# A change to a kernel

A Trainium2 kernel in Tile. Each change is traced through the code before it is run; then its result is given, and at the end why.

## The inputs

From the reference program:

~~~python
D_MODEL = 1024
BATCH = 1
SEQ = 1024
DEPTH = 2
N_A_LAYERS = (DEPTH + 1) // 2
N_B_LAYERS = DEPTH - N_A_LAYERS
HEAD_DIM = 64
N_HEADS = D_MODEL // HEAD_DIM
N_KV = 4
GQA_R = N_HEADS // N_KV
KV_DIM = N_KV * HEAD_DIM
NUM_BUCKETS = 32
MAX_DISTANCE = 2048
CMP_BLOCK = 32
CMP_STRIDE = 16
CMP_HIDDEN = 256
SEL_BLOCK = 64
SEL_TOPN = 8
SEL_Q_CHUNK = 16
FORCE_BONUS = 100.0
WIN = 256
BAND_BLOCK = 128
DILATIONS = ((128, 1), (512, 4), (2048, 16))
N_DIL = len(DILATIONS)
FFN_HIDDEN = -(-8 * D_MODEL // (3 * 256)) * 256
RMS_EPS = 1e-6
NEG_INF = -1e30
A_IN_DIM = D_MODEL + 6 * KV_DIM + 3 * N_HEADS
B_Q_DIM = N_DIL * D_MODEL
SHARED_KV_DIM = N_DIL * 2 * KV_DIM
kernel_name = "yoco_nsa_dilated_hybrid"
_drawn_inputs = setup_inputs
def setup_inputs(seed: int = 0) -> dict:
    key = jax.random.key(seed)
    ks = jax.random.split(key, 20)
    f32 = jnp.float32
    nrm = lambda k, shape, s: s * jax.random.normal(k, shape, f32)
    w = lambda k, shape, fan_in: jax.random.normal(k, shape, f32) * fan_in ** -0.5
    gain = lambda k, shape: 1.0 + 0.05 * jax.random.normal(k, shape, f32)
    cmp_in = CMP_BLOCK * HEAD_DIM
    return {
        "x": jax.random.normal(ks[0], (BATCH, SEQ, D_MODEL), f32),
        "rel_bias": nrm(ks[1], (NUM_BUCKETS, N_HEADS), 0.5),
        "norm_mix": gain(ks[2], (DEPTH, D_MODEL)),
        "norm_ffn": gain(ks[3], (DEPTH, D_MODEL)),
        "a_w_in": w(ks[4], (N_A_LAYERS, D_MODEL, A_IN_DIM), D_MODEL),
        "a_b_gate": nrm(ks[5], (N_A_LAYERS, 3 * N_HEADS), 0.1),
        "a_pe_k": nrm(ks[6], (N_A_LAYERS, CMP_BLOCK, HEAD_DIM), 0.1),
        "a_w1_k": w(ks[7], (N_A_LAYERS, cmp_in, CMP_HIDDEN), cmp_in),
        "a_w2_k": w(ks[8], (N_A_LAYERS, CMP_HIDDEN, HEAD_DIM), CMP_HIDDEN),
        "a_pe_v": nrm(ks[9], (N_A_LAYERS, CMP_BLOCK, HEAD_DIM), 0.1),
        "a_w1_v": w(ks[10], (N_A_LAYERS, cmp_in, CMP_HIDDEN), cmp_in),
        "a_w2_v": w(ks[11], (N_A_LAYERS, CMP_HIDDEN, HEAD_DIM), CMP_HIDDEN),
        "a_w_out": w(ks[12], (N_A_LAYERS, D_MODEL, D_MODEL), D_MODEL),
        "kv_norm": gain(ks[13], (D_MODEL,)),
        "kv_w": w(ks[14], (D_MODEL, SHARED_KV_DIM), D_MODEL),
        "b_w_q": w(ks[15], (N_B_LAYERS, D_MODEL, B_Q_DIM), D_MODEL),
        "b_w_out": w(ks[16], (N_B_LAYERS, D_MODEL, D_MODEL), D_MODEL),
        "ffn_w_up": w(ks[17], (DEPTH, D_MODEL, 2 * FFN_HIDDEN), D_MODEL),
        "ffn_w_down": w(ks[18], (DEPTH, FFN_HIDDEN, D_MODEL), FFN_HIDDEN),
        "final_norm": gain(ks[19], (D_MODEL,)),
    }
def setup_inputs(seed=0):
    import zlib
    import numpy as np
    out = dict(_drawn_inputs(seed))
    spreads = {}
    factors = {'norm_mix': 3.182, 'a_b_gate': 5.109, 'a_pe_k': 8.0, 'kv_norm': 5.706}
    for name, (base, spread) in spreads.items():
        noise = np.random.default_rng([zlib.crc32(name.encode()), seed]).standard_normal(out[name].shape)
        drawn = base * np.exp(spread * noise) if base else spread * noise
        out[name] = __import__('jax').numpy.asarray(drawn.astype(out[name].dtype))
    for name, factor in factors.items():
        out[name] = (out[name] * factor).astype(out[name].dtype)
    return out
~~~

## The kernel

This version passes the check below. Parts that the changes do not touch are left out, as marked.

~~~python
import math
from contextlib import ExitStack, contextmanager
import numpy as np
import concourse.bass as bass
import concourse.tile as tile
from concourse import mybir
from concourse._compat import with_exitstack
F32 = mybir.dt.float32
F32R = mybir.dt.float32r
BF = mybir.dt.bfloat16
AF = mybir.ActivationFunctionType
OP = mybir.AluOpType
# ... lines 13 to 25 left out
BANKS = dict(mm=6, cmp0=1, cmp1=1, s=3, pt=3, o=2)
# ... lines 27 to 40 left out
def shape_constants():
    c = {}
    c["ident"] = np.eye(128, dtype=np.float32)
# ... lines 44 to 70 left out
    def tile(self, shape, dtype, name, bufs=1):
        n = math.prod(shape[1:])
        if n % 128 == 0:
            return self.even.tile(shape, dtype, name=name, bufs=bufs)
        self.odd[name] = bufs * -(-n // 8)
        return self.rest.tile(shape, dtype, name=name, bufs=bufs)
# ... lines 77 to 80 left out
class Tokens:
    def __init__(self, halves):
        self.halves = halves
    def __getitem__(self, key):
        p, t, *rest = key
        if isinstance(t, slice):
            h = t.start // 4
            return self.halves[h][(p, slice(t.start - 4 * h, t.stop - 4 * h), *rest)]
# ... lines 89 to 94 left out
    def tile(self):
        k = self.i % len(self.slots)
        self.i += 1
        return self.slots[k].tile(self.shape, self.dtype, name=f"{self.tag}{k}", bufs=1)
@with_exitstack
def trunk(ctx, tc, I, out):
# ... lines 101 to 110 left out
    psum = {}
    def open_banks(*names):
        c = ExitStack()
        psum.clear()
        for ns in names:
            psum.update(dict.fromkeys(ns, pool(c, "p" + ns[0], space=PS)))
        return c
    def bank(name):
        return psum[name].tile([128, 512], F32, name=name, bufs=BANKS.get(name, 1))
# ... lines 120 to 122 left out
    ident = cst.tile([128, 128], F32, name="ident")
    nc.sync.dma_start(ident, I["ident"])
# ... lines 125 to 171 left out
    def keep(ps, n, t, prev=None):
# ... lines 173 to 175 left out
    def mm3(ps, lhs, rhs, first, last, shared=False):
        (lh, ll), (rh, rl) = lhs, rhs
        nc.tensor.matmul(ps, lh, rh, start=first, stop=False, skip_group_check=bool(shared))
        nc.tensor.matmul(ps, lh, rl, start=False, stop=False, skip_group_check=bool(shared))
        return nc.tensor.matmul(ps, ll, rh, start=False, stop=last, skip_group_check=bool(shared))
# ... lines 181 to 191 left out
    def norm_to_hT(p, xget, gains, hH, hL, t0, n, wait=None):
# ... lines 193 to 199 left out
        for k in range(KC):
            pt = bank("mm")
            for i in range(n):
                mm = nc.tensor.transpose(pt[:, i * 128:(i + 1) * 128], xs[i][:, k * 128:(k + 1) * 128], ident)
            tk = slice(t0 * 128, (t0 + n) * 128)
            prev = split(hH[k][:, tk], hL[k][:, tk], pt[:, :n * 128], gains[:, k:k + 1])
# ... lines 206 to 211 left out
    def proj_T(w, hT, evac, parts=((0, 512), (512, S))):
        (wh, wl), (hH, hL) = w, hT
        for lo, hi in parts:
            ps = bank("mm")[:, :hi - lo]
            tk = slice(lo, hi)
# ... lines 217 to 219 left out
    def tok_proj(ws, n, hT, tokens, evac, tiles=range(NT)):
        hH, hL = hT
        for t in tiles:
            ps = bank("mm")
# ... lines 224 to 236 left out
    natural = lambda t: slice(t * 128, (t + 1) * 128)
# ... lines 238 to 241 left out
    s2 = dram.tile([H, 128 * (W2 + 1)], F32, name="s2")
    def skew(t, h, pitch, off, n, rows=128):
        a = t[:]
        return bass.AP(tensor=a.tensor, offset=a.offset + h * a.ap[0][0] + off, ap=[[pitch, rows], [1, n]])
    def bias_rows(p):
        rb = p.tile([33, H], F32, name="rb")
        nc.vector.memset(rb, 1.0)
        nc.gpsimd.dma_start(rb[0:32], I["rel_bias"])
        parts = []
        for lo in range(0, NL, 512):
            n = min(512, NL - lo)
            oh = p.tile([33, 512], F32, name="oh", bufs=4)
            nc.sync.dma_start(oh[:, :n], I["onehot"][:, lo:lo + n])
            parts.append((lo, n, oh))
        def make():
            R = p.tile([H, NL], F32, name="R")
            for i, (lo, n, oh) in enumerate(parts):
                ps = bank(f"cmp{i % 2}")
                nc.tensor.matmul(ps[:H, :n], rb, oh[:, :n], start=True, stop=True)
                nc.vector.tensor_copy(R[:, lo:lo + n], ps[:H, :n])
            nc.gpsimd.dma_start(sR, R)
        return make
    def bias_skewed(t, lo, n, pitch, h, prev):
        a, r = t[:], sR[:]
        dst = bass.AP(tensor=a.tensor, offset=a.offset + h * a.ap[0][0], ap=[[pitch, 128], [a.ap[0][0], 2], [1, n]])
        src = bass.AP(tensor=r.tensor, offset=r.offset + h * NL + lo, ap=[[0, 128], [NL, 2], [1, n]])
        with after(prev):
            nc.sync.dma_start(dst, src)
    def load_k(dst, src):
        nc.sync.dma_start(f32(dst[0:64]), src)
        nc.sync.dma_start(f32(dst[64:128]), src)
    def turned(p, heads, copy, n=128):
        ps = bank("pt")
        for i, h in enumerate(heads):
            prev = nc.tensor.transpose(ps[:, i * 128:(i + 1) * 128], h, ident)
        w = len(heads) * 128
        t = p.tile([128, 512], F32, name="pT", bufs=pt_bufs[0])
        if n < 128:
            copy(t[:, :len(heads) * n].rearrange("p (h q) -> p h q", q=n),
                 ps[:, :w].rearrange("p (h q) -> p h q", q=128)[:, :, 128 - n:])
        else:
            copy(t[:, :w], ps[:, :w])
        return t, prev
    class Turns:
        def __init__(self, parts):
            self.parts, self.i = parts, 0
        def __call__(self):
            self.i += 1
            return self.parts[(self.i - 1) % len(self.parts)]
    copies, pt_bufs = [0], [5]
    def turn_blocks(p, Ps, vs, late=()):
        ops = []
        for b, v in enumerate(vs):
            copies[0] += 1
            n = 64 if b in late else 128
            t, prev = turned(p, [Ps[hp][:, e, b * 128:(b + 1) * 128] for e in range(2) for hp in range(2)],
                             (nc.scalar.copy, nc.vector.tensor_copy)[copies[0] % 2], n)
            ops.append((v, t[:, :2 * n], t[:, 2 * n:4 * n]))
        return ops, prev
    def chained(parts, prev, behind=None):
        for k, (po, ops) in enumerate(parts):
            for i, (v, *ts) in enumerate(ops):
                with after(prev), after(behind if k == i == 0 else None):
                    for e, t in enumerate(ts):
                        n = t.shape[-1] // 2
                        dst = po[64 * e:64 * e + 64, :256].rearrange("p (c q) -> p c q", c=2)[:, :, 128 - n:]
                        mm = nc.tensor.matmul(dst, v, t.rearrange("p (c q) -> p c q", c=2), start=i == 0,
                                              stop=i == len(ops) - 1, skip_group_check=True)
                prev = mm
        return prev
    def values(p, po, Ps, vs, first, last, behind=None, more=None):
        nb = len(vs)
        ends = [nb * (i + 1) // -(-nb // 3) for i in range(-(-nb // 3))]
        for lo, hi in zip([0] + ends, ends):
            ts = []
            for b in range(lo, hi):
                copies[0] += 1
                t, prev = turned(p, [Ps[hp][:, e, b * 128:(b + 1) * 128] for e in range(2) for hp in range(2)],
                                 (nc.scalar.copy, nc.vector.tensor_copy)[copies[0] % 2])
# ... lines 321 to 331 left out
    def pipelined(jobs, lag=1):
        waiting = []
        for j in jobs:
            waiting.append(j())
            while len(waiting) > (lag[0] if isinstance(lag, list) else lag):
                waiting.pop(0)()
# ... lines 338 to 357 left out
    with ExitStack() as c:
# ... lines 359 to 404 left out
        def evac_v(i):
            def f(t, ps):
                vt = sv.tile([128, G, DH], F32, name="vt", bufs=2)
                nc.scalar.copy(vt, ps[:, :256].rearrange("p (g d) -> p g d", d=DH))
# ... lines 409 to 412 left out
        with ExitStack() as c2:
# ... lines 414 to 421 left out
            fill = bank("cmp0")
# ... lines 423 to 439 left out
        with after(on_pool[0]):
            g_mix.append(gain("gmix1", I["norm_mix"][1]))
            g_ffn.extend(gain(f"gffn{i}", I["norm_ffn"][i]) for i in range(2))
            g_kv = gain("gkv", I["kv_norm"])
        cp = pool(cctx, "pc")
        def compress(i, kc2, weights):
# ... lines 446 to 451 left out
            ps = [bank(f"cmp{hd}")[:, :256] for hd in range(2)]
            for q in range(4):
                wh, wl = weights.load(I[w1][0][q * 512:(q + 1) * 512, :], 4, 256)
                for r in range(4):
# ... lines 456 to 461 left out
                    for hd in range(2):
                        hs = slice(hd * 128, (hd + 1) * 128)
# ... lines 464 to 469 left out
            ps2 = bank("cmp0")[:, :256]
# ... lines 471 to 480 left out
            else:
                nc.gpsimd.memset(vc, 0.0)
                for u in range(2):
                    own = slice(64 * u, 64 * u + 64)
# ... lines 485 to 514 left out
        def store_blockind():
            for a in range(2):
                cols = slice(a * 512, (a + 1) * 512)
# ... lines 518 to 520 left out
                nc.scalar.copy(t[:16], raw)
# ... lines 522 to 583 left out
        def load_bias(g, a, heads=range(4)):
# ... lines 585 to 587 left out
            for hh in heads:
# ... lines 589 to 593 left out
                    nc.gpsimd.affine_select(w_, t_[:, 128:512], pattern=[[1, 384]], compare_op=OP.is_ge, fill=BIG,
                                            base=-1, channel_multiplier=-1)
                    grp["TW", g, hh] = w_
                    nc.gpsimd.tensor_copy(C[:, hh, 31:63], every)
                else:
                    nc.gpsimd.tensor_copy(C[:, hh, :31], every[:, 1:])
                grp["T", g, a, hh] = t_
        def load_ks(g):
            K = grp["K", g] = [rKs.tile() for _ in range(2)]
            load_k(K[0], kS[0, g, 0])
            nc.sync.dma_start(f32(K[1][0:64]), kS[0, g, 1])
            nc.sync.dma_start(f32(K[1][64:80]), bS)
        def load_kf(g):
            grp["KF", g] = rKf.tile()
            load_k(grp["KF", g], kS[0, g, 1][:, 0:512])
        def load_kw(i):
            if i >= len(units):
                return
            g, t = units[i]
            k0 = max(t - 2, 0) * 128
            K = grp["KW", g, t] = [rKw.tile() for _ in range(2)]
            n = max((t + 1) * 128 - k0, 192)
            for z in range(2):
                nc.sync.dma_start(f32(K[z][:, :DH]), f32(kcs[z][:, g, :]))
                load_k(K[z][:, DH:DH + n], kS[1, g, z][:, k0:k0 + n])
        def load_v(i, g, a):
            t_ = grp["V", i, g, a] = (rVs if i == 0 else rVw[a]).tile()
            nc.sync.dma_start(t_, vS[i, 4 * a:4 * a + 4, :, g, :].rearrange("t p d -> p t d"))
        pcs = [kP.tile([128, 4, 64], F32, name=f"pc{i}") for i in range(3)]
        units = [(g, t) for g in range(G) for t in range(NT)]
        po_, blocks_, weights = {}, {}, {}
        first_banks = Turns(("cmp0", "cmp1"))
        score_bank = lambda: psum["s"].tile([128, 512], F32, name="s", bufs=4) if "s" in psum else bank(first_banks())
        gt = lambda g, t, br, h0, n: gates[:, t, 12 * g + 3 * h0 + br:12 * g + 3 * (h0 + n):3]
        tok = lambda t: slice(t * 128, (t + 1) * 128)
        def query(g, t, hh):
            return grp["Q", g, t // 4, hh][:, tok(t % 4)]
        def exponentials(P, n, mm, gate):
            sm = kP.tile([128, 2], F32, name="sm", bufs=8)
            for e in range(2):
                nc.scalar.activation(P[:, e, :n], P[:, e, :n], AF.Exp, bias=mm[:, e:e + 1], scale=-1.0,
                                     accum_out=sm[:, e:e + 1])
            nc.vector.reciprocal(sm, sm)
            for e in range(2):
                nc.gpsimd.tensor_scalar(P[:, e, :n], P[:, e, :n], sm[:, e:e + 1], gate(e), op0=OP.mult, op1=OP.mult)
        def near_scores(g, t, hp):
            C, K = grp["C", g], grp["KW", g, t]
            n = 128 * min(t + 1, 3)
            w = max(DH + n, 256)
            pc, pv, mx, nv = block_tiles(g, t) if hp == 0 else blocks_[g, t]
            P = weights[2, hp] = rP.tile()
            mm = kP.tile([128, 2], F32, name="m", bufs=8)
            for e in range(2):
                hh = 2 * hp + e
                q = query(g, t, hh)
                ps = score_bank()
                for z in range(2):
                    nc.tensor.matmul(ps[:, :w], q, K[z][:, :w], start=z == 0, stop=z == 1)
                nc.vector.tensor_tensor_reduce(out=P[:, e, :n], in0=ps[:, DH:DH + n], in1=grp["TW", g, hh][:, 384 - n:],
                                               scale=1.0, scalar=3e38, op0=OP.add, op1=OP.min, accum_out=mm[:, e:e + 1])
                nc.vector.tensor_tensor_reduce(out=pc[:, hh, :nv], in0=ps[:, :nv],
                                               in1=C[:, hh, 56 - 8 * t:56 - 8 * t + nv], scale=1.0, scalar=3e38,
                                               op0=OP.add, op1=OP.min, accum_out=mx[:, hh:hh + 1])
            exponentials(P, n, mm, lambda e: gt(g, t, 2, 2 * hp + e, 1))
            if hp == 1:
# ... lines 659 to 667 left out
        def block_weights(g, t):
            pc, pv, mx, nv = blocks_[g, t]
            dn = kP.tile([128, 4], F32, name="cd", bufs=3)
            for hh in range(4):
                nc.scalar.activation(pc[:, hh, :nv], pc[:, hh, :nv], AF.Exp, bias=mx[:, hh:hh + 1], scale=-1.0,
                                     accum_out=dn[:, hh:hh + 1])
            nc.vector.tensor_scalar(dn, dn, 1e-30, None, op0=OP.max)
            nc.vector.reciprocal(dn, dn)
            if t == 0:
                nc.vector.tensor_scalar(dn, dn, crow, None, op0=OP.mult)
            dg = kP.tile([128, 4], F32, name="dg", bufs=3)
            nc.vector.tensor_mul(dg, dn, gt(g, t, 0, 0, 4))
            if t >= 4:
                pn = wk.tile([128, 4, 64], F32, name="pn", bufs=2)
                nc.gpsimd.tensor_mul(pn[:, :, :nv], pv, dn[:].unsqueeze(2).to_broadcast([128, 4, nv]))
            nc.gpsimd.tensor_mul(pv, pv, dg[:].unsqueeze(2).to_broadcast([128, 4, nv]))
            if t >= 4:
                a4 = wk.tile([128, 68], F32, name="a4", bufs=2)
                nc.gpsimd.memset(a4, 0.0)
                nc.vector.tensor_reduce(a4[:, 1:1 + nv], pn[:, :, :nv].rearrange("p h n -> p n h"), axis=AX.X,
                                        op=OP.add)
                sc = wk.tile([128, 16], F32, name="sc", bufs=2)
                nc.vector.tensor_reduce(sc, a4[:, 1:65].rearrange("p (j i) -> p j i", i=4), axis=AX.X, op=OP.add)
                nc.vector.tensor_add(sc, sc, a4[:, 0:64].rearrange("p (j i) -> p j i", i=4)[:, :, 0])
                nc.vector.tensor_add(sc, sc, force[:, t, :])
                m8 = wk.tile([128, 8], F32, name="m8", bufs=2)
                nc.vector.max(out=m8, in_=sc)
                s2_ = wk.tile([128, 16], F32, name="s2", bufs=2)
                nc.vector.match_replace(out=s2_, in_to_replace=m8, in_values=sc, imm_value=-3e38)
                mk = wk.tile([128, 16], F32, name="mk", bufs=2)
                nc.vector.tensor_scalar(mk, s2_, -2e38, BIG, op0=OP.is_gt, op1=OP.mult)
                grp["mask", g, t] = mk
        def block_mask(g, t):
            if t >= 4:
                mt = bank("pt")
                nc.tensor.transpose(mt[:16, :128], grp["mask", g, t], ident)
                nc.scalar.copy(grp["QM", g][64:80, :, tok(t - 4)],
                               mt[:16, :128].unsqueeze(1).to_broadcast([16, 4, 128]))
        def near_values(g, t):
            pc = blocks_[g, t][0]
            pT, _ = turned(wk, [pc[:, 2 * c:2 * c + 2, :] for c in range(2)], nc.vector.tensor_copy)
            po = po_[g, t] = outs()
            k0 = max(t - 2, 0)
            ends[0] = values(wk, po, grp["P2", g, t], [grp["V", 1, g, b // 4][:, b % 4, :] for b in range(k0, t + 1)],
                             True, False, ends[0], (vc[:, g, :64], vc[:, g, 64:], pT[:, :256], pT[:, :256]))
        def far_scores(g, t, hp):
            n = 128 * (t + 1)
            P = weights[1, hp] = wk.tile([128, 2, 1024], F32, name="P1", bufs=4)
            mm = kP.tile([128, 2], F32, name="m", bufs=8)
            masked = t >= 4
            kh, kl = grp["K", g]
            if not masked:
                kl = grp["KF", g]
            cuts = [(0, n - 512, 0), (n - 512, n, 1)] if n > 512 else [(0, n, 1)]
            mp = wk.tile([128, 2, 2], F32, name="mp", bufs=4) if len(cuts) == 2 else None
            for e in range(2):
                hh = 2 * hp + e
                q = query(g, t, hh)
                for i, (lo, hi, a) in enumerate(cuts):
                    ps = score_bank()
                    rw = hi - lo
                    ks = slice(lo, lo + max(rw, 256))
                    nr = 80 if masked else 128
                    ql = grp["QM", g][:, hh, tok(t - 4)] if masked else q
                    nc.tensor.matmul(ps[:, :max(rw, 256)], q, kh[:, ks], start=True, stop=False)
                    nc.tensor.matmul(ps[:, :max(rw, 256)], ql[:nr], kl[:nr, ks], start=False, stop=True)
                    nc.vector.tensor_tensor_reduce(
# ... lines 735 to 764 left out
                    load_q(g + 1, 0)
                elif t == 6:
                    load_kf(g + 1)
                    load_v(1, g + 1, 0)
        load_q(0, 0)
        load_kw(0)
        load_bias(0, 1)
        for i in (1, 2):
            load_kw(i)
        load_ks(0)
        load_kf(0)
        load_v(1, 0, 0)
        load_v(0, 0, 0)
        steps = dict(a=lambda u: near_scores(*u, 0), b=lambda u: near_scores(*u, 1), c=lambda u: block_weights(*u),
                     m=lambda u: block_mask(*u), f=lambda u: far_scores(*u, 0), g=lambda u: far_scores(*u, 1),
                     n=lambda u: near_values(*u), v=lambda u: far_values(*u))
        def turn(i):
            if 0 <= i < len(units):
                loads(*units[i])
            if i >= 0:
                load_kw(i + 3)
            for what, d in [('a', 2), ('m', 0), ('f', 0), ('v', -1), ('b', 2), ('c', 2), ('n', 0), ('g', 0)]:
                if 0 <= i + d < len(units):
                    steps[what](units[i + d])
        proj_q(6)
        for i in range(-2, 0):
            turn(i)
        proj_q(7)
    hctx.close()
    banks_ctx.close()
    oT = pool(oT_ctx, "oTa", "right").tile([128, KC, S], F32, name="oT")
    with ExitStack() as c:
        kB = pool(c, "aB")
        wk = pool(c, "aw")
        c.push(open_banks(("s",), ("pt",), ("o",)))
        for r, n in ((rKs, 2), (rVs, 1), (rT, 8), (rW, 4), (rC, 1)):
            r.slots += [kB] * n
        rP.slots += [wk] * 2
        rM = Ring("QM", [128, 4, 512], F32R, [(kB, 1)])
        force = kB.tile([128, NT, 16], F32, name="force")
        nc.sync.dma_start(force, I["force"])
        o_ = psum["o"].tile([128, 512], F32, name="o", bufs=1)
        outs, ends = Turns([o_[:, :256], o_[:, 256:]]), [None]
        for i in range(0, len(units) + 1):
            turn(i)
    kctx.close()
    actx.close()
    class Pairs:
        def __init__(self, p, n, tag="", ready=()):
            self.p, self.n, self.tag, self.ready = p, n, tag, list(ready)
        def tiles(self):
            if self.ready:
                return self.ready.pop(0)
            return [self.p.tile([128, 512], F32R, name=n_ + self.tag, bufs=self.n) for n_ in ("ph", "pl")]
        def __call__(self, src, eng=None):
            h, l = self.tiles()
            self.high = nc.scalar.activation(h, src, AF.Copy)
            self.last = (eng or nc.vector).tensor_sub(l, src, f32(h))
            return h, l
    def part(t, i):
        return t[0][:, i * 128:(i + 1) * 128], t[1][:, i * 128:(i + 1) * 128]
    def staged(steps):
        run = None
        for prep in steps:
# ... lines 829 to 833 left out
    def rows_steps(spare, pairs, tmp, blocks, xr):
        X, tA, tB = [], [], []
        n = len(blocks)
        def step(ops, onX, where, sums=None, whole=False, eng=(None, None)):
# ... lines 838 to 841 left out
            def prep():
                ready = [operands(0)]
                def run():
                    banks = X if onX else [bank(spare[t % len(spare)]) for t in range(4)]
                    if onX == 1:
                        X.extend(bank(f"dx{t}") for t in range(4))
# ... lines 848 to 862 left out
            tB.append(tmp("b", i))
            nc.gpsimd.tensor_add(tA[i], a21, a22)
            nc.gpsimd.tensor_sub(tB[i], b12, b11)
            nc.gpsimd.tensor_sub(a21, a11, a21)
            nc.gpsimd.tensor_sub(b12, b22, b12)
        def sums2(i, a, b):
            (a11, a21, a12, a22), (b11, b12, b21, b22) = a, b
            nc.gpsimd.tensor_sub(tA[i], tA[i], a11)
            nc.gpsimd.tensor_sub(tB[i], b22, tB[i])
            nc.gpsimd.tensor_sub(a12, a12, tA[i])
            nc.gpsimd.tensor_sub(b21, b21, tB[i])
        P = nc.gpsimd if n > 1 else None
        A = lambda j: lambda i: blocks[i][0][j]
        B = lambda j: lambda i: blocks[i][1][j]
        T = lambda i: tA[i], lambda i: tB[i]
        return [step((A(0), B(0)), 1, [(0, 0)]),
                step((A(2), B(2)), 0, [(0, 0)]),
                step(T, 0, [(1, 1), (0, 1)], sums1),
                step(T, 2, [(0, 1)], sums2),
                step((A(2), B(3)), 0, [(0, 1)]),
                step((A(1), B(1)), 2, [(1, 1)], eng=(None, P)),
                step((A(3), B(2)), 2, [(1, 0)], whole=True, eng=(P, None))]
    class Blocks:
        def __init__(self):
            self.ops = {}
        def add(self, p, names):
            for n in names:
                self.ops[n] = [tuple(p.tile([128, 512], F32R, name=f"{n}{z}{i}") for z in "hl") for i in range(4)]
        def turned(self, name, rows):
            pts = [bank(self.banks()) for _ in range(4)]
            for j in range(4):
                for i in range(4):
                    nc.tensor.transpose(pts[i][:, j * 128:(j + 1) * 128], rows[j][:, i * 128:(i + 1) * 128], ident)
            for i in range(4):
                self.high = split(*self.ops[name][i], pts[i])
            if name == "B11":
                self.high11 = self.high
        def half(self, xr, hf, banks, xn, junk=None, sums=None, added=None, more=None, late=False):
            lo, hi = slice(0, 512), slice(512, 1024)
            junk = junk or xn
            def squares():
                ss = cst.tile([128, 8], F32, name="nss2", bufs=2)
                for j in range(4):
                    for h in range(2):
                        nc.scalar.activation(junk[h][j], xr[:, 4 * hf + j, h * 512:(h + 1) * 512], AF.Square,
                                             accum_out=ss[:, 4 * h + j:4 * h + j + 1])
                return ss
            def scaled(ss):
                rs = ss[:, 0:4]
                nc.vector.tensor_add(rs, rs, ss[:, 4:8])
                root = nc.scalar.activation(rs, rs, AF.Sqrt, bias=eps, scale=1.0 / D)
                nc.vector.reciprocal(rs, rs)
                if hf == 0:
                    self.root = root
                    nrs = cst.tile([128, 4], F32, name="nrs", bufs=2)
                    nc.scalar.activation(nrs, rs, AF.Copy, scale=-1.0)
                for j in range(4):
                    xt = xr[:, 4 * hf + j, :]
                    nc.vector.tensor_scalar(xn[0][j], xt[:, lo], rs[:, j:j + 1], None, op0=OP.mult)
                    with after(self.high if hf == 1 else None):
                        nc.scalar.activation(xn[1][j], xt[:, hi], AF.Copy, scale=rs[:, j:j + 1])
                    if hf == 0:
                        self.rs.append(rs[:, j:j + 1])
                        self.nrs.append(nrs[:, j:j + 1])
            def ahead():
# ... lines 928 to 982 left out
    def cols_steps(banks, order, pairs, tmp, ops, load, done, view=lambda x: x, eng=None):
        st = {}
        nx, ny1, ny2 = banks
        held = lambda n, name: st.setdefault(n, bank(name)) if n not in st else st[n]
        def blk(b, a, name, first, prev=None):
# ... lines 988 to 1002 left out
        def m2():
            a = pairs(st["W"][1], eng)
            def run():
                y = bank(ny1)
# ... lines 1007 to 1058 left out
    def out_steps(spare, pairs, tmp, blocks, right, xr, added):
# ... lines 1060 to 1063 left out
        def step(left, name, group, first, where, sums=None, whole=False):
# ... lines 1065 to 1074 left out
            def prep():
                ready = [operands(0)]
                def run():
                    if whole:
                        ready.extend(operands(i) for i in range(1, n))
# ... lines 1080 to 1082 left out
                    if first:
                        held[group] = [bank((f"dx{t}", spare[t])[group]) for t in range(4)]
# ... lines 1085 to 1108 left out
    def out_proj(layer, pw, pp, p, xr, oT, w, x_src, norm, added):
        sums = [pw.tile([128, 512], F32, name=f"ta{i}") for i in range(4)]
        pairs, made = Pairs(pp, 6), Pairs(p, 5)
        raw = {}
        def load(name, parts=range(4)):
            r, c = dict(B11=(0, 0), B21=(1, 0), B22=(1, 1), T1=(0, 0), T3=(0, 1), T4=(1, 0), T2=(1, 1))[name]
            cols = slice(c * 512, (c + 1) * 512)
# ... lines 1116 to 1122 left out
        def rows(ts):
# ... lines 1124 to 1128 left out
        rows(range(4))
        load("T1", range(1, 4))
        rows(range(4, NT))
        for name in ("T2", "B22", "T3", "T4"):
            load(name)
        lo, hi = slice(0, 512), slice(512, 1024)
# ... lines 1135 to 1138 left out
    def ffn(p, scratch, B, xr, layer, added):
# ... lines 1140 to 1162 left out
        def hidden(j, u):
            def ahead(f):
                if j == 1:
                    raw[2].clear()
# ... lines 1167 to 1186 left out
            def m4(f=steps[5][1]):
                if j == 0:
                    raw[1].clear()
# ... lines 1190 to 1195 left out
        def down_steps(j, u):
            st = {}
            def first():
# ... lines 1199 to 1203 left out
                st["s"].insert(4, st["s"].pop(5))
# ... lines 1205 to 1210 left out
        seq, prev, pairs_of = [], [], {}
# ... lines 1212 to 1222 left out
        def then(prep, f):
            def both():
# ... lines 1225 to 1229 left out
            return both
        for j in range(0, NJ, 2):
# ... lines 1232 to 1252 left out
            if j == 2:
                steps.insert(0, prev.pop(0))
            for i, f in enumerate(steps, j == 2):
                seq.append(f)
                if i % 2 and prev:
                    seq.append(prev.pop(0))
# ... lines 1259 to 1262 left out
        def last(after, norm):
# ... lines 1264 to 1268 left out
            for hf in range(2):
# ... lines 1270 to 1273 left out
                for ts in ((0, 1), (2,), (3,)) if hf == 0 else ((0,), (1,), (2,), (3,)):
                    if ts == (2,) and run is not None:
                        rest = run()
                    accs = {(t, c): bank(banks()) for t in ts for c in range(2)}
# ... lines 1278 to 1299 left out
    def dense(layer, w, x_src, oT, tail, near, far):
        lo, hi = slice(0, 512), slice(512, 1024)
# ... lines 1302 to 1328 left out
    def project_B(c, B, xr, scratch):
# ... lines 1330 to 1381 left out
        def tokens_out(n):
            i = jobs[n][1]
            got = {}
            def done(a, r, C):
# ... lines 1386 to 1392 left out
                for t in range(NT):
# ... lines 1394 to 1401 left out
                    pt = bank(banks())
                    for s in range(2):
                        nc.tensor.transpose(pt[:, s * 128:(s + 1) * 128], cols(got[s, hf]), ident)
                    vt = vts()
                    nc.scalar.copy(vt, pt[:, :256])
# ... lines 1407 to 1428 left out
                           lambda: raw[n], done, view_of(n))
            def third(f=s[2][1]):
                if 0 < n < len(jobs) - 1:
                    load(n + 1)
                return f()
            s[2] = s[2][0], third
            return s
        hidden_done = B.ops["m3"]
        with waiting(hidden_done):
            load(0)
            load(1)
        rows = [[xr[:, 4 + t, h * 512:(h + 1) * 512] for t in range(4)] for h in range(2)]
        sums = scratch[10:13] + [own("nr")]
        norm = B.half(xr, 1, ("dx0", "dx1", "dx2", "dx3"), rows,
                      ([own("s2"), own("d1"), own("c"), own("s2")], [own("d1"), own("c"), own("s2"), own("d1")]), sums, late=True)
        def behind(f):
            with waiting(hidden_done):
                return f()
        held_back = lambda ss: [(n, lambda f=f: behind(f)) for n, f in ss]
        fs = [f for _, f in held_back(steps(1))]
        seq, end = B.first_steps(held_back(steps(0)), norm, fs[:2]) + fs[2:5], fs[5:]
        for n in range(2, len(jobs)):
            fs = [f for _, f in steps(n)]
            seq += fs[:2] + end + fs[2:5]
            end = fs[5:]
        staged(seq + end)
    dense(0, I["a_w_out"][0], x_in, oT, (begin_B, project_B), "left", "right")
    oT_ctx.close()
    oT_ctx, bctx = ExitStack(), ExitStack()
    oT = pool(oT_ctx, "oTb", "left").tile([128, KC, S], F32, name="oTb")
    bC, bA = pool(bctx, "bC", "right"), pool(bctx, "bA", "right")
    pt_bufs[0] = 6
    with ExitStack() as c:
        wk = pool(c, "bw")
        bB = pool(c, "bB")
        c.push(open_banks(("s",), ("pt",), ("o",)))
        crows = [bB.tile([128, S], F32R, name=f"crow{i}") for i in range(2)]
        rs_f = wk.tile([128, 512], F32, name="mrow", bufs=1)[:].rearrange("p (q n) -> p q n", n=128)
        rowsel = bB.tile([128, 4, 128], F32R, name="rowsel")
        rQ = [Ring(f"Q{i}", [128, S], F32R, [(bB if i == 0 else bA, 4)]) for i in range(3)]
        rK = [Ring(f"K{i}", [128, S], F32 if i == 2 else F32R, [(bB if i == 0 else bA, 2)]) for i in range(3)]
        rV = [Ring(f"V{i}", [128, NT, DH], F32, [(bB if i == 0 else bA, 1)]) for i in range(3)]
        rT0 = Ring("T0", [128, 256], F32, [(bC, 5)])
        rT12 = Ring("T12", [128, 384], F32, [(bA, 4), (bB, 4)])
        grp = {}
        def load_first():
            T = {}
            for i in (1, 2):
                T[i] = grp[i, 0] = [rQ[i].tile() for _ in range(4)], [rK[i].tile() for _ in range(3 - i)], rV[i].tile()
            vloads = []
            for lo, hi in ((0, 256), (256, 512), (512, 1024)):
                for i in (1, 2):
                    Q, K, V = T[i]
                    for hh in range(4):
                        nc.sync.dma_start(f32(Q[hh][:, lo:hi]), qB[i, hh][:, lo:hi])
                    if hi > 512 and i == 1:
                        continue
                    ks = slice(2 * lo, 2 * hi) if i == 1 else slice(lo + 128 * (lo > 0), min(hi + 128, S))
                    for z in range(len(K)):
                        for b in range(2):
                            dst = K[z][b * 64:(b + 1) * 64, ks]
                            nc.sync.dma_start(f32(dst) if i == 1 else dst, kBs[i, 0, z][:, ks])
                    vs = slice(ks.start // 128, ks.stop // 128)
                    vloads.append(lambda V=V, i=i, vs=vs: nc.sync.dma_start(
# ... lines 1493 to 1505 left out
                        load_k(k, kBs[i, g, z])
            nc.sync.dma_start(V, vBs[i, :, :, g, :].rearrange("t p d -> p t d"))
            grp[i, g] = Q, K, V
        def load_T12(g, e):
            T = []
            for hh in range(4):
                t_ = rT12.tile()
                nc.sync.dma_start(t_[:, :256], skew(s1, 4 * g + hh, W1, 255 - e, 256))
                bias_load = nc.sync.dma_start(t_[:, 256:], skew(s2, 4 * g + hh, W2, 127, 128))
                T.append(t_)
            grp["T12", g, e] = T
            if (g, e) == (2, 0):
                for store in last_stores:
                    tc.add_manual_dep(store.ins, bias_load.ins.name, mybir.DependencyInfo(
                        mybir.DependencyClass.Sync, mybir.DependencyReason.DATA), reason="order")
        def load_T0(g):
            T = []
            for hh in range(4):
                t_ = rT0.tile()
                nc.sync.dma_start(t_, skew(sA, 4 * g + hh, WA, 127 + 768, 256))
                nc.gpsimd.affine_select(t_, t_, pattern=[[1, 256]], compare_op=OP.is_ge, fill=BIG,
                                        base=0, channel_multiplier=-1)
                T.append(t_)
            grp["T0", g] = T
        weights = [None, None]
        o_ = psum["o"].tile([128, 512], F32, name="o", bufs=1)
        outs, behind, held = Turns([o_[:, :256], o_[:, 256:]]), [None], []
        def unit(key, hp, stats, slot, score, bias, n, blocks, dst, late=()):
            P = weights[hp] = wk.tile([128, 2, 384], F32, name="P", bufs=6)
            both = list(weights)
            for e in range(2):
                hh = 2 * hp + e
                ps = psum["s"].tile([128, 512], F32, name="s", bufs=4)
                score(ps, hh)
                nc.vector.tensor_tensor_reduce(out=P[:, e, :n], in0=ps[:, :n], in1=bias(hh), scale=1.0,
                                               scalar=3e38, op0=OP.add, op1=OP.min,
                                               accum_out=stats[:, slot, hh:hh + 1])
            for e in range(2):
                hh = 2 * hp + e
                nc.scalar.activation(P[:, e, :n], P[:, e, :n], AF.Exp, bias=stats[:, slot, hh:hh + 1], scale=-1.0,
                                     accum_out=stats[:, slot, 4 + hh:5 + hh])
            def back():
                if hp == 0:
                    return
                ops, prev = turn_blocks(wk, both, blocks, late)
                held.append((dst, outs(), ops[::-1]))
                if len(held) == 2:
                    behind[0] = chained([h[1:] for h in held[::-1]], prev, behind[0])
                    for d, po, _ in held[::-1]:
                        nc.vector.tensor_copy(d, po[:, :256].rearrange("p (c q) -> p c q", q=128))
                    held.clear()
            return back
        def wide_job(g, r, hp):
            (Q1, K1, V1), (Q2, K2, V2) = grp[1, g], grp[2, g]
            def score(ps, hh):
                qs = slice(r * 128, (r + 1) * 128)
                c1 = (r % 4) * 256
                for z in range(2):
                    prev = nc.tensor.matmul(ps[:, 0:256], Q1[hh][:, qs], K1[z][:, c1:c1 + 256],
                                            start=z == 0, stop=z == 1)
                with after(prev):
                    nc.tensor.matmul(ps[:, 256:384], f32(Q2[hh])[:, qs], K2[0][:, qs], start=True, stop=True)
            st12, st0, o12 = grp["st", g]
            return unit((g, 1, r), hp, st12, r, score, lambda hh: grp["T12", g, r // 4][hh], 384,
                        [V1[:, 2 * (r % 4), :], V1[:, 2 * (r % 4) + 1, :], V2[:, r, :]],
# ... lines 1571 to 1573 left out
            k0 = max(t - 1, 0)
            n = 128 * (t + 1 - k0)
            def score(ps, hh):
                for z in range(2):
                    nc.tensor.matmul(ps[:, :256], Q0[hh][:, t * 128:(t + 1) * 128],
                                     K0[z][:, k0 * 128:k0 * 128 + 256], start=z == 0, stop=z == 1)
            st12, st0, o12 = grp["st", g]
            return unit((g, 0, t), hp, st0, t, score, lambda hh: grp["T0", g][hh][:, 256 - n:], n,
                        [V0[:, b, :] for b in range(k0, t + 1)], oT[:, 2 * g:2 * g + 2, t * 128:(t + 1) * 128])
        def merge(g):
            st12, st0, o12 = grp["st", g]
            s12 = wk.tile([128, NT, 8], F32, name="s12", bufs=2)
            nc.gpsimd.dma_start(sB[g].rearrange("(j r) c -> j r c", r=8), st12)
            nc.gpsimd.dma_start(s12, sB[g].rearrange("(t p) c -> p t c", p=128))
            yield
            crow = crows[g % 2]
            for hf in range(2):
                yield
                cc = wk.tile([128, 4, 8], F32, name="cc", bufs=2)
                mx = wk.tile([128, 4, 4], F32, name="mx", bufs=2)
                ts = slice(4 * hf, 4 * hf + 4)
                nc.vector.tensor_tensor(mx, st0[:, ts, 0:4], s12[:, ts, 0:4], op=OP.min)
                nc.vector.tensor_sub(cc[:, :, 0:4], mx, st0[:, ts, 0:4])
                nc.vector.tensor_sub(cc[:, :, 4:8], mx, s12[:, ts, 0:4])
                nc.scalar.activation(cc, cc, AF.Exp)
                nc.vector.tensor_mul(mx, cc[:, :, 0:4], st0[:, ts, 4:8])
                nc.vector.tensor_mul(s12[:, ts, 0:4], cc[:, :, 4:8], s12[:, ts, 4:8])
                nc.vector.tensor_add(mx, mx, s12[:, ts, 0:4])
                nc.vector.reciprocal(mx, mx)
                for a in range(2):
                    nc.vector.tensor_mul(cc[:, :, 4 * a:4 * a + 4], cc[:, :, 4 * a:4 * a + 4], mx)
                yield
                px = bank("pt")
                for t in range(4):
                    nc.tensor.transpose(px[:8, t * 128:(t + 1) * 128], cc[:, t, :], ident)
                tk = slice(hf * 512, (hf + 1) * 512)
                split(crow[0:8, tk], crow[32:40, tk], px[:8])
                for q in range(2):
                    yield
                    for a, o_ in ((0, oT[:, 2 * g + q, tk]), (1, o12[:, q, tk])):
                        px = bank("pt")
                        nc.tensor.matmul(px, rowsel[:, 2 * a + q, :], crow[:, tk], start=True, stop=True)
                        nc.vector.tensor_mul(o_, o_, px)
                    nc.gpsimd.tensor_add(oT[:, 2 * g + q, tk], oT[:, 2 * g + q, tk], o12[:, q, tk])
        def jobs():
            def loads12(g):
                load(1, g)
                load_T12(g, 0)
                load(2, g)
                load_T12(g, 1)
            load_T12(0, 0)
            load_first()
            load_T12(0, 1)
            nc.sync.dma_start(rs_f, I["rowsel"])
            nc.vector.tensor_copy(rowsel, rs_f)
            for crow in crows:
                for a in range(2):
                    nc.scalar.activation(crow[:, a * 512:(a + 1) * 512], rs_f, AF.Copy, scale=0.0)
            for g in range(G):
                grp["st", g] = (wk.tile([128, NT, 8], F32, name="st12", bufs=2),
                                wk.tile([128, NT, 8], F32, name="st0", bufs=2),
                                wk.tile([128, 2, S], F32, name="o12", bufs=2))
                for r in range(8):
                    for hp in range(2):
                        yield lambda: wide_job(g, r, hp)
                        if g > 0:
                            next(merges[g - 1], None)
                    if r == 1:
                        load(0, g)
                        load_T0(g)
                merges[g] = merge(g)
                for t in range(NT):
                    for hp in range(2):
# ... lines 1647 to 1656 left out
    def begin_final(p, B, xr):
# ... lines 1658 to 1660 left out
        def write(t):
# ... lines 1662 to 1665 left out
            for i in range(2):
                cs = slice(i * 512, (i + 1) * 512)
# ... lines 1668 to 1708 left out
~~~

## The check

Each version is built for the chip and then run in the instruction-level simulator with its race detector on. The run must end, and the outputs must be finite and agree with the reference within bounds. A version can fail by a data race, a semaphore race, a deadlock, NaN or inf, wrong values, a read of memory that it has not written, or a refusal by the build. The simulator fills memory that was never written with NaN and refuses most reads of bytes that still belong to an earlier tile. Tile gives a tile its slot at its first write; tiles of one tag take their slots in the order in which the code first writes them, while other ready work may be reordered; a deadlock over slots is found when the kernel is built.

## Change 1, to the kernel above

~~~diff
--- before.py
+++ after.py
@@ -892,7 +892,9 @@
             pts = [bank(self.banks()) for _ in range(4)]
             for j in range(4):
                 for i in range(4):
-                    nc.tensor.transpose(pts[i][:, j * 128:(j + 1) * 128], rows[j][:, i * 128:(i + 1) * 128], ident)
+                    for r, k in ((0, i), (64, i ^ 1)):
+                        nc.tensor.transpose(pts[k][:, j * 128 + r:j * 128 + r + 64],
+                                            rows[j][r:r + 64, k * 128:(k + 1) * 128], ident[r:r + 64, r:r + 64])
             for i in range(4):
                 self.high = split(*self.ops[name][i], pts[i])
             if name == "B11":
~~~

### Trace

1. The diff has one hunk, in `Blocks.turned`. One full transpose per (j, i) becomes two half transposes, with (r, k) = (0, i) and (64, i ^ 1). Each reads `rows[j][r:r + 64, k * 128:(k + 1) * 128]` and `ident[r:r + 64, r:r + 64]`. Each writes `pts[k][:, j * 128 + r:j * 128 + r + 64]`. The four PSUM tiles `pts`, their tags, the `split` calls and the SBUF pools are unchanged. No semaphore is written by hand.

2. Shapes. The input is 64 partitions by 128 columns, so the transpose is 128 partitions by 64 columns, which matches the output slice. The identity block is 64 by 64 and starts on partition r, the same start partition as the input. The Trainium skill, "TensorE: Matmul & The Clock Gate", states that the tile's row position must equal the SBUF start partition of the operands, at 0, 32, 64 or 96, and that its column position follows the PSUM output's start partition. Here the positions are (0, 0) and (64, 0), both on that list. The operands are fp32 in SBUF and the output is fp32 in PSUM. The operands are legal by these rules.

3. Coverage for j = 0, in issue order, with A for r = 0 and B for r = 64:
- i = 0: A writes pts[0] columns 0:64, B writes pts[1] columns 64:128.
- i = 1: A writes pts[1] columns 0:64, B writes pts[0] columns 64:128.
- i = 2: A writes pts[2] columns 0:64, B writes pts[3] columns 64:128.
- i = 3: A writes pts[3] columns 0:64, B writes pts[2] columns 64:128.

For j = 2 the columns are 256:320 and 320:384. For j = 3 they are 384:448 and 448:512. Since i ^ 1 permutes 0..3, every bank gets both halves for every j. All 512 columns are written once before `split(*self.ops[name][i], pts[i])` reads them, so no unwritten byte is read.

4. Values. Column j * 128 + r + c of pts[k] receives row r + c of `rows[j]`, features k * 128 onward, because the same k indexes source and destination. `ident[64:128, 64:128]` of `np.eye(128)` is a 64 by 64 identity. The result equals the original full transpose.

5. Written-bits. Can one transpose spoil an earlier one in the same bank? A first write clears bits and leaves data, and the column ranges are disjoint. Nothing accumulates in these banks between the transposes and `split`. The flag that `transpose` sets is not printed, and the column layout gives it no new way to matter.

6. Neighbours on TensorE. Do two different row tiles write one bank with nothing between them? The stream for j = 0 is A→pts0, B→pts1, A→pts1, B→pts0, A→pts2, B→pts3, A→pts3, B→pts2. Inside one i the swap puts A and B in different banks. Across i it does not: the second instruction (B, rows 64:128) and the third (A, rows 0:64) both write pts[1], back to back. The sixth and seventh do the same on pts[3]. Both outputs span all 128 partitions, so they share all four quadrants of the bank. This repeats for j = 1, 2 and 3, which gives eight adjacent pairs per call. pts[0] also receives A at position 1 and B at position 4.

7. Does program order close it? The TensorE page cited in step 2 states that matmuls start and end in program order, but also that matmuls in distinct row groups run concurrently, a few nanoseconds apart. The Trainium skill, "PSUM — Partial Sum Buffer", states that different row tiles may not access one bank at the same time, that software must synchronise them, and that such writes raised the collision error on trn2. A different address in the same bank and quadrant still collides, so disjoint columns do not help.

8. Does a wait exist? Tile serialises same-bank pairs of two different engines, but two TensorE instructions get queue order only, and that is not enough across row tiles. The two writes go to one tile and both are TensorE instructions, so no wait joins them. The hunk has no `after(...)` and no manual dependency. The original used the full array for every transpose, so the case did not arise. The pair B→pts[1], A→pts[1] is left unsynchronised.

9. Remaining places. PSUM and SBUF use is unchanged, and the banks are still first written in the order 0, 1, 2, 3, so no new slot cycle appears. The instruction count rises from 16 to 32 per call. The callers of `turned` are in lines left out. `self.high11` is set in `turned`, and the blocks it fills feed the later steps.

10. Weighing. Shapes, coverage and values hold, and no build rule is broken by the printed lines. The one fault is the same-bank write from row tiles 0 and 64, adjacent on every schedule that keeps program order. The forecast is a PSUM bank conflict reported as a data race at the first call of `Blocks.turned`, on pts[1].

Verdict before the run: it fails with a data race (chance of passing: 14 in 100).

### Result

The version failed with a data race.

~~~text
PsumBankConflict: PSUM bank conflict (core 0): PE WRITE(dr1_9487) and the earlier PE WRITE(dr1_9487) both use PSUM bank 5, partitions 0-31, and nothing orders them: the earlier instruction is PE instruction #3958 and engine PE is only synchronized with PE instructions through #3942. PSUM collision: two Tensor Engine matmuls from different row tiles (stationary operands at SBUF partitions 64 and 0, tiling mode 64x128) write the same PSUM bank quadrant (partitions 0-127 and 0-127) without ordering. The PE array runs different row tiles of one tiling mode concurrently; on trn2 this is NRT error 1004 (PSUM_COLLISION) at 4 or more fp32 columns per matmul and silently wrong sums at 1-2 columns.
Prior Instruction I-9491 :  PE Matmult out=[dt.float32@dr1_9487_set+64:[[512, 128], [1, 64]]] in=[dt.float32@ident_67_set+8256:[[128, 64], [1, 64]], dt.float32@xn00_8847_set+32896:[[512, 64], [1, 128]]] start_tensor_calc=True stop_tensor_calc=True is_transpose=True tile_size=(64, 128) tile_position=(64, 0) 
Current Instruction I-9492 :  PE Matmult out=[dt.float32@dr1_9487_set:[[512, 128], [1, 64]]] in=[dt.float32@ident_67_set:[[128, 64], [1, 64]], dt.float32@xn00_8847_set+128:[[512, 64], [1, 128]]] start_tensor_calc=True stop_tensor_calc=True is_transpose=True tile_size=(64, 128) tile_position=(0, 0) 
Current Instruction Traceback:
  File 
~~~

## Trying a fix

Steps 6 to 8 found this: I-9491 (position (64, 0)) and I-9492 (position (0, 0)) write `dr1_9487`, bank 5, which is `pts[1]`; PE is synchronized only through #3942. The repair must give each row tile its own banks. No other printed transpose repeats the slip.

~~~diff
--- before.py
+++ after.py
@@ -894,8 +894,15 @@
                 for i in range(4):
                     for r, k in ((0, i), (64, i ^ 1)):
-                        nc.tensor.transpose(pts[k][:, j * 128 + r:j * 128 + r + 64],
+                        at = k % 2 * 256 + j * 64
+                        nc.tensor.transpose(pts[k - k % 2 + r // 64][:, at:at + 64],
                                             rows[j][r:r + 64, k * 128:(k + 1) * 128], ident[r:r + 64, r:r + 64])
             for i in range(4):
-                self.high = split(*self.ops[name][i], pts[i])
+                h, l = self.ops[name][i]
+                cut = lambda x, r: x[:, 0:512].rearrange("p (j c) -> p j c", c=128)[:, :, r:r + 64]
+                at = i % 2 * 256
+                for r in (0, 64):
+                    src = pts[i - i % 2 + r // 64][:, at:at + 256].rearrange("p (j c) -> p j c", c=64)
+                    self.high = nc.scalar.activation(cut(h, r), src, AF.Copy)
+                    nc.vector.tensor_sub(cut(l, r), src, cut(f32(h), r))
             if name == "B11":
                 self.high11 = self.high
~~~

Banks 0 and 2 now take only row tile 0, banks 1 and 3 only row tile 64; each fills 8 × 64 = 512 columns, first written in order 0 to 3. The copies restore the columns. The risks are the left-out `f32`, whose result must accept `rearrange`, and ScalarE and VectorE now meeting in a bank that two evacuations share, which Tile should serialise. A pass is likely. Chance of passing: 82 in 100.

The patched version passed the check.

The run confirms the fix in the simulator; the patched version was not run on a chip. The patch cures the fault: the half transposes stay, each bank has one row tile. "The repair must give each row tile its own banks" is too strong, since a wait between the writes would also do. The patch gives up the one `split` call per block for two evacuations. The bodies of `split` and `f32` are in left-out lines, so only the run shows that the new copies do the same work.

## Why change 1 failed

The deciding rule is in the Trainium skill, "PSUM — Partial Sum Buffer": different row tiles must not access one bank at the same time, and software must synchronise them. Its measured error 1004 starts at 4 fp32 columns; these writes have 64, so a chip would be expected to raise it too (not run). Before the change every transpose here was full, one row tile, so queue order sufficed.

The trace in hindsight. Step 6 decided it by listing the issue order, and its count of eight adjacent pairs holds: two per j, four values of j. Steps 7 and 8 supplied the rule and the missing wait.

The message settles the flag left open in step 5, `start_tensor_calc=True`, and confirms the tile positions of step 2. The conflict stopped the check before the values of step 4 could be compared; the patched version, with the same inputs but other bank columns, then agreed with the reference. "The first call" in step 10 rested on left-out callers; it is likely, but the message does not say so.

To carry over. When a transpose or matmul is split into row tiles, write out the TensorE issue order across loop trips and check that no two different row tiles of one tiling mode write the same PSUM bank and quadrant without a wait or an explicit drain. Disjoint columns do not protect them; a fixed bank per row tile does.
